# A change to a kernel

A Trainium2 kernel in raw Bass. Each change is traced through the code before it is run; then its result is given, and at the end why.

## The inputs

From the reference program:

~~~python
D_MODEL = 1024
BATCH = 1
SEQ = 128
DEPTH = 2
DEC_BATCH = 1
DEC_SEQ = 512
PAST_LEN = 128
GRID_W = 64
N_HEADS = 8
N_KV = 2
HEAD_DIM = 64
GQA = N_HEADS // N_KV
WINDOW = 128
BLOCK = 128
ATT_SCALE = HEAD_DIM ** -0.5
ROPE_BASE = 10000.0
ROPE_PAIRS = HEAD_DIM // 4
DN_HEADS = 4
DK = 128
DV = 128
DN_CONV = 5
CHUNK = 64
N_DIR = 2
ATT_Q = N_HEADS * HEAD_DIM
ATT_KV = N_KV * HEAD_DIM
DN_QK = DN_HEADS * DK
DN_V = DN_HEADS * DV
DN_CONV_CH = 2 * DN_QK + DN_V
MIX_WIDTH = ATT_Q + DN_V
IN_DIM = ATT_Q + 2 * ATT_KV + DN_CONV_CH + DN_V + 2 * N_DIR * DN_HEADS
SPLIT_POINTS = (ATT_Q, ATT_Q + ATT_KV, ATT_Q + 2 * ATT_KV, ATT_Q + 2 * ATT_KV + DN_CONV_CH,
                ATT_Q + 2 * ATT_KV + DN_CONV_CH + DN_V,
                ATT_Q + 2 * ATT_KV + DN_CONV_CH + DN_V + N_DIR * DN_HEADS)
N_EXPERTS = 16
N_GROUPS = 4
EXPERTS_PER_GROUP = N_EXPERTS // N_GROUPS
TOP_K = 2
D_FF = 512
EPS = 1e-6
kernel_name = "hybrid_swa_gdn_grouped_moe_diffusion_step"
~~~

The reference program's inputs, by name, type and shape:

~~~text
x_prompt: float32 [1, 128, 1024]
x_sample: float32 [1, 512, 1024]
cache_k: float32 [1, 2, 128, 2, 64]
cache_v: float32 [1, 2, 128, 2, 64]
state_dn: float32 [1, 2, 2, 4, 128, 128]
c: float32 [1, 1024]
c_ctx: float32 [1024]
w_ada: float32 [2, 1024, 6144]
b_ada: float32 [2, 6144]
norm_attn: float32 [2, 1024]
norm_ffn: float32 [2, 1024]
w_in: float32 [2, 1024, 2832]
conv_w: float32 [2, 5, 1536]
a_log: float32 [2, 2, 4]
dt_bias: float32 [2, 2, 4]
q_norm: float32 [2, 64]
k_norm: float32 [2, 64]
sink: float32 [2, 8]
o_norm: float32 [2, 128]
w_out: float32 [2, 1024, 1024]
router_w: float32 [1024, 16]
router_bias: float32 [16]
w_gate: float32 [2, 16, 1024, 512]
w_up: float32 [2, 16, 1024, 512]
w_down: float32 [2, 16, 512, 1024]
~~~

## The kernel

This version passes the check below. Parts that the changes do not touch are left out, as marked.

~~~python
from contextlib import ExitStack
import concourse.bass as bass
from concourse import mybir
import math
import numpy as np
ALU = mybir.AluOpType
ACT = mybir.ActivationFunctionType
AX = mybir.AxisListType
F32 = mybir.dt.float32
I32 = mybir.dt.int32
F32R = mybir.dt.float32r
P = 128
# ... lines 13 to 19 stand in the diff
GRID_W = 64
NH, NKV, HD = 8, 2, 64
GQA = NH // NKV
NDIR, DH, DK = 2, 4, 128
# ... lines 24 to 26 left out
ATT_Q, ATT_KV = NH * HD, NKV * HD
# ... lines 28 to 32 left out
NE, NG, EPG = 16, 4, 4
FF = 512
KF = FF // P
EPS = 1e-6
ATT_SCALE = HD ** -0.5
ROPE_BASE, PAIRS = 10000.0, HD // 4
HB = 64
LEVELS = [2, 4, 8, 16, 32]
BF16 = mybir.dt.bfloat16
PIECES, PIECE = 6, 2048
MAXC = 2 * T // P + NE - 1
ZERO = 256
BIG = 1e30
# ... lines 46 to 77 left out
    at, cols, out = 0, {}, []
# ... lines 79 to 83 left out
    return cols, np.ascontiguousarray(np.concatenate(out, axis=1))
# ... lines 85 to 92 left out
class Phase:
    def __init__(self, nc, ctx, name, l=0):
        self.nc, self.ctx, self.name, self.l, self.sems, self.soft = nc, ctx, name, l, [], []
    def sb(self, name, shape, dt=F32):
        return self.ctx.enter_context(self.nc.sbuf_tensor(f"{self.name}_{name}_{self.l}", shape, dt))
    def sem(self, name):
        s = self.ctx.enter_context(self.nc.semaphore(f"{self.name}_{name}_{self.l}"))
        self.sems.append(s)
        return s
# ... lines 102 to 105 left out
    def close(self):
        if self.soft:
            self.nc.gpsimd.dma_reset()
        for run in runs(s.num for s in self.sems):
            self.nc.gpsimd.sem_clear(run)
        self.nc.all_engine_barrier()
class Chain:
    def __init__(self, eng, sem):
        self.eng, self.sem, self.n = eng, sem, 0
    def link(self, ins):
        self.n += 1
        ins.then_inc(self.sem, 1)
        self.eng.wait_ge(self.sem, self.n)
def col(ap, n=P):
    return ap.unsqueeze(2).to_broadcast([ap.shape[0], ap.shape[1], n])
def row(ap, m):
# ... lines 122 to 254 stand in the diff
        src = A.w_in[l:l + 1].rearrange("a (k p) n -> p (a k) n", p=P)
        eng.dma_start(G.first_view, src[:, :, Q0:Q0 + 512]).then_inc(G.q_in, 16)
    if rows:
        for n, dst in enumerate(G.mod_view):
            eng.dma_start(dst, A.mod_rows[l][:, n * D:(n + 1) * D].partition_broadcast(P)).then_inc(G.mod_in, 16)
def x_stats(ph, G, l, act, junk, ready):
    sq, lns = ph.sem("x_sq_done"), ph.sem("x_ln_done")
    for t in range(NT):
        ready(t)
        if t:
            act.wait_ge(sq, t)
        act.activation(junk, G.x[:, t, :], ACT.Square, accum_out=G.rstd[:, l, t:t + 1]).then_inc(sq, 1)
    act.wait_ge(sq, NT)
    act.activation(G.rstd[:, l, :], G.rstd[:, l, :], ACT.Ln, bias=G.eps[:, :], scale=1.0 / D).then_inc(lns, 1)
    act.wait_ge(lns, 1)
    return act.activation(G.rstd[:, l, :], G.rstd[:, l, :], ACT.Exp, scale=-0.5)
class Adaln:
    def __init__(self, ph, G, A, l, which, hi_of, lo_of, rows, junk):
        self.ph, self.G, self.A, self.l, self.which, self.hi_of, self.lo_of = ph, G, A, l, which, hi_of, lo_of
# ... lines 274 to 284 stand in the diff
            act.activation(self.hi_of(t, half), self.turned_half(t, half), ACT.Copy).then_inc(self.act_took, 1)
    def turned_half(self, t, half):
        return self.G.ps[:, 2 * (t % 2) + half, :].rearrange("p (k n) -> p k n", k=4)
# ... lines 288 to 295 stand in the diff
        dve.scalar_tensor_tensor(out=self.rows[:, b, :], in0=G.x[:, t, :], scalar=self.rstd[:, t:t + 1],
                                 in1=self.scale[:, c, :], op0=ALU.mult, op1=ALU.mult).then_inc(self.scaled, 1)
        dve.wait_ge(self.scaled, t + 1)
        dve.tensor_tensor(self.rows[:, b, :], self.rows[:, b, :], self.shift[:, c, :], ALU.add).then_inc(self.h_ready, 1)
# ... lines 300 to 318 left out
def projection_phase(nc, l, A, G, M):
    QKH = NH + NKV
    NQK = 2 * DH
    with ExitStack() as ctx:
        ph = Phase(nc, ctx, "projection", l)
        h_hi = ph.sb("hT_hi", [P, KD, T], F32R)
        KH = KD // 2
        flat = lambda a: a[:, :, :].rearrange("p a b -> p (a b)")
# ... lines 327 to 334 left out
        at = [0]
# ... lines 336 to 338 left out
        ring, raw, cvs, gain = carve(RS, KD, 512), carve(RC, LINE), carve(RC, OUTL), carve(QKH, HD)
        kctx, cwr = carve(ATT_KV), carve(P)[0:NCONV * CT, :]
        spare = M.kv[:, NT * DNV:2 * NT * DNV]
        ada = Adaln(ph, G, A, l, 0, hi_of, lo_of, spare[:, 0:2 * D].rearrange("p (a n) -> p a n", a=2), flat(cvs)[:, 0:D])
        cwT = ph.sb("cwT", [P, NCONV * CT])
        ss, rs = ph.sb("qk_ss", [P, NT, QKH]), ph.sb("qk_rs", [P, NT, QKH])
# ... lines 345 to 355 left out
        loaded = [ph.sem(f"in_loaded{i}") for i in range(RS)]
# ... lines 357 to 359 left out
        s_ = {n: ph.sem(n) for n in names}
# ... lines 361 to 373 left out
        BC = 136
# ... lines 375 to 381 left out
        blocks = [(QG, slice(P * b, P * (b + 1))) for b in range(4)] + [(KVG, slice(BC * b, BC * (b + 1))) for b in range(2)]
        QB, KVB = 4, 2
# ... lines 384 to 386 left out
        def raw_block(n, of=ring):
            g, cols = blocks[n]
            return of[:, g % RS, :, cols]
        def high_block(n):
            g, cols = blocks[n]
            return c_hi[:, (n - CB0) % 2] if CB0 <= n < ZB0 else high_of(g)[:, :, cols]
        def low_block(dve, n):
            dve.wait_ge(s_["w_hi"], n + 1)
            dve.tensor_tensor(raw_block(n, ring_r), raw_block(n), high_block(n).bitcast(F32), ALU.subtract).then_inc(s_["w_lo"], 1)
        with nc.Block() as block:
# ... lines 397 to 404 stand in the diff
                    if g == KVG:
                        sp.wait_ge(ada.h_ready, NT)
# ... lines 407 to 427 left out
            def _(pool):
                pool.memset(raw[:, :, :], 0.0).then_inc(s_["pads"], 1)
# ... lines 430 to 518 left out
            def _(act):
# ... lines 520 to 545 left out
                def high(n):
                    g = blocks[n][0]
                    act.wait_ge(*((G.q_in, 16 * (l + 1)) if g == QG else (loaded[g % RS], landed[g])))
                    if CB0 + 2 <= n < ZB0:
                        act.wait_ge(s_["chan"], n - CB0 - 1)
# ... lines 551 to 561 stand in the diff
                        ada.act_take(act, t + 1)
# ... lines 563 to 628 left out
            def _(dve):
# ... lines 630 to 674 left out
# ... lines 675 to 689 stand in the diff
                        for n in range(QB, CB0):
                            low_block(dve, n)
# ... lines 692 to 739 left out
                for t in range(NT):
# ... lines 741 to 746 stand in the diff
    PER = GQA
    assert PAIRN == PER * NT
    with ExitStack() as ctx:
        ph = Phase(nc, ctx, "mixer", l)
# ... lines 751 to 766 left out
        names = ("chain par_in s_in s_zero yf_zero s_out r_p g_p kq_p x0_p t1_p xx_p yy_p t1l_p yl_p ks_p xz_p qs_p qku_p ds_p "
                 "e_done b_done bl_done n1_done nt_done y0_done qk_done x0_done t1_done x_done y_done yf_done t1l_done yo_done "
# ... lines 769 to 774 stand in the diff
# ... lines 775 to 785 left out
        flat = lambda a: a.rearrange("p h n -> p (h n)")
        half = lambda b: slice(HB * b, HB * (b + 1))
        bank = lambda b: G.ps[:, b, :].rearrange("p (h n) -> p h n", h=DH)
        blocks = lambda b, c=0: G.ps[:, b, 256 * c:256 * (c + 1)].rearrange("p (h n) -> p h n", h=DH)
        with nc.Block() as block:
            @block.sync
            def _(sp):
# ... lines 793 to 807 stand in the diff
                    return pool.tensor_tensor(NTb[:, slot, d], Bt[:, d], row(G.c(f"level{level}_{d}"), DH), ALU.mult)
# ... lines 809 to 835 left out
            def _(pe):
# ... lines 837 to 864 left out
                def values(n):
# ... lines 866 to 869 left out
                    for i, x in enumerate(run):
                        for kv in range(NKV):
                            v = (vctx[:, half(kv)] if x == NT else
                                 G.qkv[:, x, ATT_Q + ATT_KV + kv * HD:ATT_Q + ATT_KV + (kv + 1) * HD])
                            mm = pe.matmul(G.ps[half(kv), 6, 0:P], v, pT[:, kv, i * P:(i + 1) * P],
                                           start=(i == 0), stop=(i == len(run) - 1))
                    mm.then_inc(s_["pv_p"], 1)
                def next_scores(n):
# ... lines 878 to 883 stand in the diff
                    mm.then_inc(s_[sem], 1)
                def eight(b, c, lhsT, rhs, sem):
# ... lines 886 to 974 left out
            def _(act):
# ... lines 976 to 983 left out
                def take(n):
# ... lines 985 to 990 stand in the diff
                        act.wait_ge(s_["r_p"], at(s, d))
                        for h in range(DH):
                            ins = act.activation(E[:, d, h, :], G.ps[:, d, h * P:(h + 1) * P], ACT.Exp,
                                                 bias=M.bias[:, d, tt[d], h:h + 1])
# ... lines 995 to 1026 left out
            def _(dve):
# ... lines 1028 to 1032 left out
                def stats(n):
# ... lines 1034 to 1043 left out
                                                     op0=ALU.mult, op1=ALU.min))
# ... lines 1045 to 1050 stand in the diff
                    for kv in range(NKV):
                        ins = dve.tensor_scalar(pr[:, kv, 0:nk], pr[:, kv, 0:nk], rden[:, kv:kv + 1], None, ALU.mult)
# ... lines 1053 to 1128 left out
def tail_phase(nc, l, A, G, M, R):
    with ExitStack() as ctx:
# ... lines 1131 to 1137 stand in the diff
        mT, hT = G.qkvT[:, 0:DH, 0:T], G.qkvT[:, DH:DH + KD, 0:T]
        def pool_of(buffer):
            flat, at = buffer, [0]
            def take(*shape):
                at[0] += math.prod(shape)
                view = flat[:, at[0] - math.prod(shape):at[0]]
                if len(shape) == 1:
                    return view
                names = "abcd"[:len(shape)]
                return view.rearrange(f"p ({' '.join(names)}) -> p {' '.join(names)}", **dict(zip(names, shape)))
# ... lines 1148 to 1150 left out
        of_qkv = pool_of(G.qkv[:, :, :].rearrange("p t n -> p (t n)"))
# ... lines 1152 to 1159 stand in the diff
        mrow, mcol = of_k(P)[0:4 * KD, :], of_k(4 * KD)
        lg, sc = of_q(NT, NE), of_q(NT, NE)
        bi, slot, tmp2 = (of_k(NT, NE) for _ in range(3))
# ... lines 1163 to 1167 left out
        ge = ph.sb("ge", [P, 2 * NT, MAXC + 1])
# ... lines 1169 to 1179 stand in the diff
        s_ = {n: ph.sem(n) for n in names}
        with nc.Block() as block:
            @block.sync
            def _(sp):
# ... lines 1184 to 1197 left out
# ... lines 1198 to 1206 stand in the diff
                    sp.dma_start(R.raw[:, j, :], piece_of(A, l, 0, j)).then_inc(s_["raw_in"], 16)
# ... lines 1208 to 1215 stand in the diff
                pool.tensor_tensor(rows[:, b, :], rows[:, b, :], rstd[:, t:t + 1].to_broadcast([P, D]), ALU.mult).then_inc(s_["scaled"], 1)
                pool.wait_ge(s_["scaled"], NT + 1)
                pool.tensor_tensor(rows[:, b, :], rows[:, b, :], shift[:, 1, :], ALU.add).then_inc(s_["h_ready"], 1)
            @block.tensor
            def _(pe):
# ... lines 1221 to 1243 left out
                def logits(t, h):
                    pe.wait_ge(s_["x_took"], 2 * t + h + 1)
                    out = G.ps[:, BM, 0:NE] if t == NT - 1 else G.ps[:, BL, t * NE:(t + 1) * NE]
                    for k in range(4 * h, 4 * h + 4):
# ... lines 1248 to 1256 stand in the diff
                pe.transpose(G.ps[:, BL, 0:4 * KD], mrow[:, :], G.c("ident")[0:4 * KD, 0:4 * KD]).then_inc(s_["mrow_p"], 1)
# ... lines 1258 to 1268 left out
                for r in range(NR):
# ... lines 1270 to 1281 left out
                        pe.wait_ge(s_["rwc_done"], 1)
# ... lines 1283 to 1289 stand in the diff
                pe.wait_ge(s_["sel_ready"], 1)
                for t in range(NT):
                    mm = pe.matmul(G.ps[0:NE, BX + 1, 0:1], sel[:, t, :], G.onesb[:, 0:1], start=(t == 0), stop=(t == NT - 1))
                mm.then_inc(s_["cnt_p"], 1)
                for t in range(NT):
                    for u in range(t + 1):
# ... lines 1296 to 1306 stand in the diff
                                   start=(i == 0), stop=(i == 2 * NT - 1))
                mm.then_inc(s_["idx_p"], 1)
            @block.scalar
            def _(act):
# ... lines 1311 to 1319 left out
                def store(t):
                    act.wait_ge(s_["h_ready"], t + 1)
                    act.dma_start(A.h_table[t * P:(t + 1) * P, :], rows[:, t % 3, :]).then_inc(s_[f"h_out{t % 3}"], 16)
                act.activation(sqb, M.o[:, :, :], ACT.Square).then_inc(s_["sq_done"], 1)
                act.wait_ge(s_["ss_done"], 1)
                act.activation(rs[:, :, :], ss[:, :, :], ACT.Ln).then_inc(s_["ln_done"], 1)
                act.wait_ge(s_["ln_done"], 1)
# ... lines 1327 to 1334 stand in the diff
                    if h == 0 and t + 1 < NT:
# ... lines 1336 to 1350 left out
                act.activation(warm[:, 1:2], G.eps[:, :], ACT.Sigmoid)
# ... lines 1352 to 1361 stand in the diff
            def _(dve):
# ... lines 1363 to 1420 left out
                for r in range(NR):
# ... lines 1422 to 1427 left out
                    if h == 0 and t:
# ... lines 1429 to 1436 stand in the diff
                dve.wait_ge(s_["xt_p"], NR)
                dve.tensor_copy(hT[:, 4:8, last * P:T], G.ps[:, BX + 1, :].rearrange("p (k n) -> p k n", k=4)).then_inc(s_["x_took"], 1)
# ... lines 1439 to 1491 left out
                ch.link(dve.tensor_tensor(den[:, :], R.gates[:, 0, :], R.gates[:, 1, :], ALU.add))
# ... lines 1493 to 1500 stand in the diff
        ph = Phase(nc, ctx, "expert", l)
        raw = R.raw
        w_hi = ph.sb("w_hi", [P, PIECES, PIECE], F32R)
# ... lines 1504 to 1511 left out
        warm = ph.sb("warm", [P, 1])
# ... lines 1513 to 1538 left out
            def _(sp):
                with sp.Fori(0, NE - 1) as e:
                    for j in range(PIECES):
                        sp.wait_ge(w_lo_done, e * PIECES + (j + 1))
                        sp.dma_start(raw[:, j, :], piece_of(A, l, e + 1, j)).then_inc(raw_in[j], 16)
                if l + 1 < DEPTH:
                    sp.wait_ge(w_lo_done, (NE - 1) * PIECES + 4)
                    load_first(sp, A, G, l + 1, True, True)
                sp.wait_ge(w_lo_done, (NE - 1) * PIECES + 5)
                sp.dma_start(G.gate_view, A.mod_rows[l][:, 5 * D:6 * D].partition_broadcast(P)).then_inc(G.gate_in, 16)
# ... lines 1549 to 1628 left out
                def take(k):
                    act.wait_ge(xt_p, k + 2)
                    act.wait_ge(u_p, k + 1)
                    act.activation(x_hi[:, :], turned, ACT.Copy).then_inc(x_hi_done, 1)
# ... lines 1633 to 1679 left out
                def take(k):
                    dve.wait_ge(x_hi_done, k + 1)
                    dve.tensor_tensor(x_lo[:, :], turned, x_hi[:, :].bitcast(F32), ALU.subtract).then_inc(x_lo_done, 1)
# ... lines 1683 to 1718 left out
        ph = Phase(nc, ctx, "combine", l)
        yy = ph.sb("yy", [P, NT, 2, D])
        gate = G.gate_view
        junk = ph.sb("x_squares", [P, D])
        got = [ph.dma_sem(G.soft[f"y_got{t}"]) for t in range(NT)]
        first, both, gated, added, x_out = (ph.sem(n) for n in ("first", "both", "gated", "added", "x_out"))
        with nc.Block() as block:
            @block.sync
            def _(sp):
                if l + 1 == DEPTH:
                    for t in range(NT):
                        dst = A.y_prompt[0] if t == 0 else A.y_sample[0][(t - 1) * P:t * P, :]
                        sp.wait_ge(added, t + 1)
                        sp.dma_start(dst, G.x[:, t, :]).then_inc(x_out, 16)
                    sp.wait_ge(x_out, 16 * NT)
            @block.gpsimd
            def _(pool):
                for t in range(NT):
                    for n in range(2):
                        pool.indirect_dma_start(out=yy[:, t, n, :], out_offset=None, in_=A.y_table,
                                                in_offset=bass.IndirectOffsetOnAxis(ap=R.slots[:, n, t:t + 1], axis=0))\
                            .then_inc(got[t], 16)
                for t in range(NT):
                    pool.wait_ge(got[t], 32)
            @block.scalar
            def _(act):
                load_ln_exp(act)
                for t in range(NT):
                    act.wait_ge(got[t], 32)
                    act.activation(yy[:, t, 0, :], yy[:, t, 0, :], ACT.Copy, scale=R.gates[:, 0, t:t + 1]).then_inc(first, 1)
                if l + 1 < DEPTH:
                    x_stats(ph, G, l + 1, act, junk[:, :], lambda t: act.wait_ge(added, t + 1))
# ... lines 1751 to 1765 left out
def build(nc, A, const_cols, n_const, layers=DEPTH):
    with ExitStack() as top:
        def sb(name, shape, dt=F32, ctx=top):
            return ctx.enter_context(nc.sbuf_tensor(name, shape, dt))
        G = Names()
        G.ps = top.enter_context(nc.psum_tensor("ps", [P, 8, 512], F32))
        G.const = sb("consts_sb", [P, n_const])
        G.c = lambda name: G.const[:, const_cols[name][0]:const_cols[name][1]]
        G.x = sb("x_sb", [P, NT, D])
        G.eps, G.lnq = sb("eps", [P, 1]), sb("lnq", [P, 1])
        G.zero = sb("zero", [P, ZERO])
        G.eyeb, G.maskb = sb("eye_bf", [P, P], BF16), sb("mask_bf", [P, 2, P], BF16)
        G.onesb, G.beforeb = sb("ones_bf", [P, P], BF16), sb("before_bf", [P, P], BF16)
        def rounded(name, shape):
            with nc.sbuf_tensor(name, shape, F32R) as t:
                return t
        G.raw_r = rounded("shared_r", [P, PIECES * PIECE])
        G.raw = sb("shared", [P, PIECES * PIECE])
# ... lines 1784 to 1789 left out
        G.carve = carve
        G.first_view = carve(0, (KD, 512))
        G.mod_view = [carve(KD * 512 + n * 2 * D, (2, D)) for n in range(2)]
        G.gate_view = carve(4 * PIECE, (2, D))
# ... lines 1794 to 1807 stand in the diff
                R.slots = sb(f"slots_{l}", [P, 2, NT], I32, ctx=moe)
# ... lines 1809 to 1814 left out
                with ExitStack() as mixer:
# ... lines 1816 to 1821 left out
                    M = Names()
# ... lines 1823 to 1845 left out
    cols, consts = constants()
# ... lines 1847 to 1852 left out
    args["consts"] = nc.dram_tensor("in_consts", consts.shape, F32, kind="ExternalInput").ap()
    for name, shape in _OUTS:
        args[name] = nc.dram_tensor("out_" + name, shape, F32, kind="ExternalOutput").ap()
    A = Names()
    (A.x_prompt, A.x_sample, A.cache_k, A.cache_v, A.state_dn, A.c, A.c_ctx, A.w_ada, A.b_ada, A.norm_attn, A.norm_ffn,
     A.w_in, A.conv_w, A.a_log, A.dt_bias, A.q_norm, A.k_norm, A.sink, A.o_norm, A.w_out, A.router_w, A.router_bias,
     A.w_gate, A.w_up, A.w_down) = [args[name] for name in _INS]
    A.consts = args["consts"]
    A.y_prompt, A.y_sample, A.new_k, A.new_v, A.new_state = [args[name] for name, _ in _OUTS]
# ... lines 1862 to 1864 left out
~~~

## The check

Each version is built for the chip and then run in the instruction-level simulator with its race detector on. The run must end, and the outputs must be finite and agree with the reference within bounds. A version can fail by a data race, a semaphore race, a deadlock, NaN or inf, wrong values, a read of memory that it has not written, or a refusal by the build. The simulator fills memory that was never written with NaN and refuses most reads of bytes that still belong to an earlier tile. The race detector takes semaphore waits and drains, with what follows from them, as order. Queue order serves between TensorE's matmuls and transposes, except in the row-tile case below; on another engine it does not order a compute instruction's write after an earlier compute instruction's read, whatever the distance. It also counts as data races, when nothing orders them, two engines on one PSUM bank and 32-partition quadrant, reads included; two matmuls from different row tiles of one tiling mode into one bank and quadrant; and two Pool instructions in which different Q7 cores both read or both write the same 16 partitions, the cores being counted from each operand's start partition. A wait on an engine's compute instruction covers its earlier compute instructions. Most reads of SBUF or PSUM bytes last written under another tensor's name are refused, padding included.

## Change 1, to the kernel above

~~~diff
--- before.py
+++ after.py
@@ -13,7 +13,6 @@
 D = 1024
 KD = D // P
 DEPTH = 2
-SETUP_LAYERS = (0,)
 SEQ, DEC_SEQ, PAST = 128, 512, 128
 NT = (SEQ + DEC_SEQ) // P
 T = NT * P
@@ -122,133 +121,107 @@
     return ap.unsqueeze(1).to_broadcast([ap.shape[0], m, ap.shape[1]])
 def load_ln_exp(act):
     act.add_instruction(mybir.InstLoadActFuncSet(name=act.bass.get_next_instruction_name(), act_func_set_id=LN_EXP_SET))
-class Modulation:
-    ROUNDS, COLS, STRIP = 3, 2048, 32
-    def __init__(self, ph, G, A, l, slots, banks, tag, gains=None, rows=None):
-        self.G, self.A, self.l, self.ring, self.slots, self.banks = G, A, l, slots, len(slots), banks
-        self.rows = ph.sb(tag + "mod", [P, self.ROUNDS, 512]) if rows is None else rows
-        self.bias = ph.sb(tag + "ada_bias", [P, self.ROUNDS, 512])
-        self.gains = ph.sb(tag + "gains", [P, 512])[:, :] if gains is None else gains
-        self.loaded = [ph.sem(f"{tag}ada_loaded{i}") for i in range(self.slots)]
-        self.cleared, self.small_in = ph.sem(tag + "ada_cleared"), ph.sem(tag + "ada_small_in")
-        self.item_done, self.row_ready, self.rows_out = (ph.sem(tag + n) for n in ("ada_item", "mod_ready", "mod_out"))
+class FirstRows:
+    COLS, STRIP = 2048, 32
+    def __init__(self, ph, G, A, bank):
+        self.G, self.A, self.bank = G, A, bank
+        self.ring = ph.sb("ada_ring", [P, KD, self.COLS])
+        self.rows, self.bias, self.gains = (ph.sb(n, [P, 512]) for n in ("mod", "ada_bias", "gains"))
+        self.loaded = [ph.sem(f"ada_loaded{k}") for k in range(KD)]
+        self.cleared, self.small_in, self.rows_p, self.row_ready, self.rows_out = (
+            ph.sem(n) for n in ("ada_cleared", "ada_small_in", "ada_rows", "mod_ready", "mod_out"))
     def clear(self, pool):
-        pool.memset(self.bias[:, :, :], 0.0).then_inc(self.cleared, 1)
+        pool.memset(self.bias[:, :], 0.0).then_inc(self.cleared, 1)
         pool.memset(self.gains[:, :], 0.0).then_inc(self.cleared, 1)
     def load_small(self, eng):
-        A, l = self.A, self.l
+        A = self.A
         eng.wait_ge(self.cleared, 2)
-        bias = A.b_ada[l:l + 1, :].rearrange("a (r j n) -> a r j n", j=4, n=512)
         for j in range(4):
-            eng.dma_start(self.bias[self.STRIP * j:self.STRIP * j + 2, :, :],
-                          bias[:, :, j, :].to_broadcast([2, self.ROUNDS, 512])).then_inc(self.small_in, 16)
-            gain = (A.norm_ffn, A.norm_attn)[j // 2]
-            eng.dma_start(self.gains[self.STRIP * j:self.STRIP * j + 2, :],
-                          gain[l:l + 1, (j % 2) * 512:(j % 2 + 1) * 512].to_broadcast([2, 512])).then_inc(self.small_in, 16)
-    def load(self, eng, n):
-        r, k = n // KD, n % KD
-        if n >= self.slots:
-            eng.wait_ge(self.item_done, n - self.slots + 1)
-        eng.dma_start(self.ring[n % self.slots], self.A.w_ada[self.l, k * P:(k + 1) * P, r * self.COLS:(r + 1) * self.COLS])\
-           .then_inc(self.loaded[n % self.slots], 16)
-    def pe_item(self, pe, n):
-        r, k, slot = n // KD, n % KD, n % self.slots
-        pe.wait_ge(self.loaded[slot], 16 * (n // self.slots + 1))
-        if k == 0 and r >= len(self.banks):
-            pe.wait_ge(self.row_ready, (1, 3, 4)[r - len(self.banks)])
-        bank = self.banks[r % len(self.banks)]
+            at = slice(self.STRIP * j, self.STRIP * j + 2)
+            eng.dma_start(self.bias[at, :], A.b_ada[0:1, j * 512:(j + 1) * 512].to_broadcast([2, 512])).then_inc(self.small_in, 16)
+            if j >= 2:
+                eng.dma_start(self.gains[at, :], A.norm_attn[0:1, (j - 2) * 512:(j - 1) * 512].to_broadcast([2, 512])).then_inc(self.small_in, 16)
+    def load(self, eng, k):
+        eng.dma_start(self.ring[:, k, :], self.A.w_ada[0, k * P:(k + 1) * P, 0:self.COLS]).then_inc(self.loaded[k], 16)
+    def products(self, pe):
+        for k in range(KD):
+            pe.wait_ge(self.loaded[k], 16)
+            for j in range(4):
+                at = self.STRIP * j
+                mm = pe.matmul(self.G.ps[at:at + self.STRIP, self.bank, :], self.G.condT[:, k, :], self.ring[:, k, j * 512:(j + 1) * 512],
+                               start=(k == 0), stop=(k == KD - 1))
+        mm.then_inc(self.rows_p, 1)
+    def dve_rows(self, dve):
+        dve.wait_ge(self.small_in, 16 * 6)
+        dve.wait_ge(self.rows_p, 1)
+        dve.tensor_tensor(self.rows[:, :], self.G.ps[:, self.bank, :], self.bias[:, :], ALU.add).then_inc(self.row_ready, 1)
+        dve.wait_ge(self.row_ready, 1)
+        dve.scalar_tensor_tensor(out=self.rows[64:P, :], in0=self.rows[64:P, :], scalar=1.0, in1=self.gains[64:P, :],
+                                 op0=ALU.add, op1=ALU.mult).then_inc(self.row_ready, 1)
+    def store(self, eng):
+        eng.wait_ge(self.row_ready, 2)
         for j in range(4):
-            at = self.STRIP * j
-            mm = pe.matmul(self.G.ps[at:at + self.STRIP, bank, :], self.G.condT[:, k, :], self.ring[slot][:, j * 512:(j + 1) * 512],
-                           start=(k == 0), stop=(k == KD - 1))
-        mm.then_inc(self.item_done, 1)
-    def dve_row(self, dve, r):
-        if r == 0:
-            dve.wait_ge(self.small_in, 16 * 8)
-        dve.wait_ge(self.item_done, (r + 1) * KD)
-        dve.tensor_tensor(self.rows[:, r, :], self.G.ps[:, self.banks[r % len(self.banks)], :], self.bias[:, r, :],
-                          ALU.add).then_inc(self.row_ready, 1)
-        part = {0: slice(64, P), 2: slice(0, 64)}.get(r)
-        if part:
-            dve.wait_ge(self.row_ready, r + 1 + (r == 2))
-            dve.scalar_tensor_tensor(out=self.rows[part, r, :], in0=self.rows[part, r, :], scalar=1.0,
-                                     in1=self.gains[part, :], op0=ALU.add, op1=ALU.mult).then_inc(self.row_ready, 1)
-    READY = 5
-    def store(self, eng):
-        eng.wait_ge(self.row_ready, self.READY)
-        dst = self.A.mod_rows[self.l].rearrange("c (r j n) -> c r j n", j=4, n=512)
-        for j in range(4):
-            eng.dma_start(dst[:, :, j, :], self.rows[self.STRIP * j:self.STRIP * j + 2, :, :]).then_inc(self.rows_out, 16)
+            eng.dma_start(self.A.mod_rows[0][:, j * 512:(j + 1) * 512],
+                          self.rows[self.STRIP * j:self.STRIP * j + 2, :]).then_inc(self.rows_out, 16)
         eng.wait_ge(self.rows_out, 16 * 4)
-def setup_phase(nc, A, G, layers):
+def setup_phase(nc, A, G):
     with ExitStack() as ctx:
         ph = Phase(nc, ctx, "setup")
         crow = ph.sb("crow", [2 * KD, P])
         csig = ph.sb("csig", [2 * KD, P])
-        rings = [ph.sb(f"m{l}_ada_ring", [P, 5, Modulation.COLS]) for l in layers]
-        mods = [Modulation(ph, G, A, l, [ring[:, i, :] for i in range(5)], (2 + 2 * l, 3 + 2 * l), f"m{l}_")
-                for l, ring in zip(layers, rings)]
+        junk = ph.sb("x_squares", [P, D])
+        first = FirstRows(ph, G, A, 2)
         const_in, c_in, x_in = ph.sem("const_in"), ph.sem("c_in"), ph.sem("x_in")
         act_c, pe_c, cond_ready = ph.sem("act_c"), ph.sem("pe_c"), ph.sem("cond_ready")
-        NITEM = Modulation.ROUNDS * KD
-        blocks = ExitStack()
-        block = blocks.enter_context(nc.Block())
-        @block.sync
-        def _(sp):
-            sp.dma_start(crow[0:KD, :], A.c_ctx.rearrange("(k p) -> k p", p=P)).then_inc(c_in, 16)
-            sp.dma_start(crow[KD:2 * KD, :], A.c.rearrange("a (k p) -> (a k) p", p=P)).then_inc(c_in, 16)
-            sp.dma_start(G.c("ident"), A.consts[:, G.const_cols["ident"][0]:G.const_cols["ident"][1]]).then_inc(const_in, 16)
-            for m in mods:
-                for n in range(NITEM):
-                    m.load(sp, n)
-            sp.dma_start(G.x[:, 0, :], A.x_prompt[0]).then_inc(x_in, 16)
-            sp.dma_start(G.x[:, 1:NT, :], A.x_sample[0].rearrange("(t p) n -> p t n", p=P)).then_inc(x_in, 16)
-            rest = G.const_cols["ident"][1]
-            sp.dma_start(G.const[:, rest:], A.consts[:, rest:]).then_inc(const_in, 16)
-            load_first(sp, A, G, 0, True, False)
-            sp.wait_ge(x_in, 32)
-            sp.wait_ge(const_in, 32)
-        @block.gpsimd
-        def _(pool):
-            for m in mods:
-                m.clear(pool)
-        @block.scalar
-        def _(act):
-            act.wait_ge(c_in, 32)
-            act.activation(csig[:, :], crow[:, :], ACT.Silu).then_inc(act_c, 1)
-            load_ln_exp(act)
-            for m in mods:
-                m.load_small(act)
-            for m in mods:
-                m.store(act)
-        @block.tensor
-        def _(pe):
-            pe.wait_ge(const_in, 16)
-            pe.wait_ge(act_c, 1)
-            pe.transpose(G.ps[:, 0, 0:2 * KD], csig[:, :], G.c("ident")[0:2 * KD, 0:2 * KD]).then_inc(pe_c, 1)
-            pe.wait_ge(cond_ready, 4)
-            for m in mods:
-                for n in range(NITEM):
-                    m.pe_item(pe, n)
-        @block.vector
-        def _(dve):
-            dve.memset(G.zero[:, :], 0.0)
-            dve.memset(G.eps[:, :], EPS).then_inc(cond_ready, 1)
-            dve.memset(G.lnq[:, :], -0.5 * float(np.log(DK))).then_inc(cond_ready, 1)
-            dve.memset(G.condT[:, :, :], 0.0).then_inc(cond_ready, 1)
-            dve.wait_ge(pe_c, 1)
-            dve.wait_ge(cond_ready, 3)
-            dve.tensor_copy(G.condT[:, :, 0:2], G.ps[:, 0, 0:2 * KD].rearrange("p (c k) -> p k c", c=2)).then_inc(cond_ready, 1)
-            for m in mods:
-                for r in range(Modulation.ROUNDS):
-                    m.dve_row(dve, r)
-            dve.wait_ge(const_in, 32)
-            dve.tensor_copy(G.eyeb[:, :], G.c("ident"))
-            dve.tensor_copy(G.onesb[:, :], G.c("ones"))
-            dve.tensor_copy(G.beforeb[:, :], G.c("before"))
-            for d, tri in ((0, "upper"), (1, "lower")):
-                dve.tensor_scalar(G.maskb[:, d, :], G.c(tri), 1.0, BIG, ALU.subtract, ALU.mult)
-        blocks.close()
+        with nc.Block() as block:
+            @block.sync
+            def _(sp):
+                sp.dma_start(crow[0:KD, :], A.c_ctx.rearrange("(k p) -> k p", p=P)).then_inc(c_in, 16)
+                sp.dma_start(crow[KD:2 * KD, :], A.c.rearrange("a (k p) -> (a k) p", p=P)).then_inc(c_in, 16)
+                sp.dma_start(G.c("ident"), A.consts[:, G.const_cols["ident"][0]:G.const_cols["ident"][1]]).then_inc(const_in, 16)
+                for k in range(KD):
+                    first.load(sp, k)
+                sp.dma_start(G.x[:, 0, :], A.x_prompt[0]).then_inc(x_in, 16)
+                sp.dma_start(G.x[:, 1:NT, :], A.x_sample[0].rearrange("(t p) n -> p t n", p=P)).then_inc(x_in, 16)
+                load_first(sp, A, G, 0, True, False)
+                rest = G.const_cols["ident"][1]
+                sp.dma_start(G.const[:, rest:], A.consts[:, rest:]).then_inc(const_in, 16)
+            @block.gpsimd
+            def _(pool):
+                first.clear(pool)
+            @block.scalar
+            def _(act):
+                act.wait_ge(c_in, 32)
+                act.activation(csig[:, :], crow[:, :], ACT.Silu).then_inc(act_c, 1)
+                load_ln_exp(act)
+                first.load_small(act)
+                first.store(act)
+                load_first(act, A, G, 0, False, True)
+                act.wait_ge(cond_ready, 1)
+                x_stats(ph, G, 0, act, junk[:, :], lambda t: act.wait_ge(x_in, 32))
+            @block.tensor
+            def _(pe):
+                pe.wait_ge(const_in, 16)
+                pe.wait_ge(act_c, 1)
+                pe.transpose(G.ps[:, 0, 0:2 * KD], csig[:, :], G.c("ident")[0:2 * KD, 0:2 * KD]).then_inc(pe_c, 1)
+                pe.wait_ge(cond_ready, 4)
+                first.products(pe)
+            @block.vector
+            def _(dve):
+                dve.memset(G.eps[:, :], EPS).then_inc(cond_ready, 1)
+                dve.memset(G.lnq[:, :], -0.5 * float(np.log(DK))).then_inc(cond_ready, 1)
+                dve.memset(G.condT[:, :, :], 0.0).then_inc(cond_ready, 1)
+                dve.memset(G.zero[:, :], 0.0)
+                dve.wait_ge(pe_c, 1)
+                dve.wait_ge(cond_ready, 3)
+                dve.tensor_copy(G.condT[:, :, 0:2], G.ps[:, 0, 0:2 * KD].rearrange("p (c k) -> p k c", c=2)).then_inc(cond_ready, 1)
+                first.dve_rows(dve)
+                dve.wait_ge(const_in, 32)
+                dve.tensor_copy(G.eyeb[:, :], G.c("ident"))
+                dve.tensor_copy(G.onesb[:, :], G.c("ones"))
+                dve.tensor_copy(G.beforeb[:, :], G.c("before"))
+                for d, tri in ((0, "upper"), (1, "lower")):
+                    dve.tensor_scalar(G.maskb[:, d, :], G.c(tri), 1.0, BIG, ALU.subtract, ALU.mult)
         ph.close()
 def load_first(eng, A, G, l, queries, rows):
     if queries:
@@ -274,11 +247,8 @@
         self.shift, self.scale = G.mod_view
         self.rows, self.nrow, self.junk = rows, rows.shape[1], junk
         self.rstd = G.rstd[:, l, :]
-        self.rs = ph.sem("rstd_ready")
         self.scaled, self.h_ready = ph.sem("h_scaled"), ph.sem("h_ready")
         self.turned, self.act_took, self.dve_took = ph.sem("h_turned"), ph.sem("act_took"), ph.sem("dve_took")
-    def act_stats(self, act):
-        x_stats(self.ph, self.G, self.l, act, self.junk, lambda t: None).then_inc(self.rs, 1)
     def act_take(self, act, t):
         for half in range(2):
             act.wait_ge(self.turned, 2 * t + half + 1)
@@ -288,8 +258,6 @@
     def dve_tile(self, dve, t):
         G, c, b = self.G, int(t > 0), t % self.nrow
         if t == 0:
-            if self.l in SETUP_LAYERS:
-                dve.wait_ge(self.rs, 1)
             dve.wait_ge(G.mod_in, 32 * (self.l + 1))
         if t >= self.nrow:
             dve.wait_ge(self.turned, 2 * (t - self.nrow) + 2)
@@ -397,8 +365,6 @@
             @block.sync
             def _(sp):
                 src = A.w_in[l:l + 1].rearrange("a (k p) n -> p (a k) n", p=P)
-                if l in SETUP_LAYERS:
-                    load_first(sp, A, G, l, False, True)
                 for g, slices in enumerate(groups):
                     if g == QG:
                         continue
@@ -551,11 +517,8 @@
                     elif n >= ZB0:
                         act.wait_ge(s_["chan"], CT - 4 + (n - ZB0) + 1)
                     act.activation(high_block(n), raw_block(n), ACT.Copy).then_inc(s_["w_hi"], 1)
-                if l in SETUP_LAYERS:
-                    ada.act_stats(act)
-                else:
-                    for n in range(QB):
-                        high(n)
+                for n in range(QB):
+                    high(n)
                 ada.act_take(act, 0)
                 for t in range(NT):
                     if t + 1 < NT:
@@ -675,15 +638,9 @@
                 def normalize(ct):
                     dve.wait_ge(s_["rn_done"], ct + 1)
                     dve.tensor_tensor(G.qkvT[:, ct, :], G.qkvT[:, ct, :], rn, ALU.mult).then_inc(s_["normed"], 1)
-                if l in SETUP_LAYERS:
-                    dve.wait_ge(G.q_in, 16 * (l + 1))
-                    for n in range(QB):
-                        dve.tensor_copy(high_block(n), raw_block(n)).then_inc(s_["w_hi"], 1)
-                    for n in range(QB):
-                        low_block(dve, n)
                 for t in range(NT):
                     ada.dve_tile(dve, t)
-                    if t == 0 and l not in SETUP_LAYERS:
+                    if t == 0:
                         for n in range(QB):
                             low_block(dve, n)
                     if t == NT - 1:
@@ -741,6 +698,85 @@
                     dve.wait_ge(s_["kt_p"], t + 1)
                     dve.tensor_copy(M.krow[:, t, :], G.ps[:, t % 2, :]).then_inc(s_["k_taken"], 1)
         ph.close()
+class Units:
+    STRIP, N = 32, 128
+    NU = 6 * D // 512
+    def __init__(self, ph, G, A, l):
+        self.G, self.A, self.l = G, A, l
+        self.todo = [(l, u) for u in range(4, self.NU)] + [(l + 1, u) for u in range(4) if l + 1 < DEPTH]
+        self.left = G.qkv[:, :, 0:512]
+        flat = G.qkvT[:, 2 * DH:3 * DH, :].rearrange("p a n -> p (a n)")
+        self.right = flat[:, 0:(KD - NT) * 512].rearrange("p (k n) -> p k n", n=512)
+        at = (KD - NT) * 512
+        self.bias = flat[0:DEPTH * self.NU, at:at + 512]
+        self.scales = [c for c in self.todo if c[1] in (2, 3, 8, 9)]
+        self.gains = flat[:, at + 512:at + 512 + len(self.scales) * self.N].rearrange("p (a n) -> p a n", n=self.N)
+        self.rows = ph.sb("mod", [P, 2, self.N])
+        self.cleared, self.small_in, self.loaded, self.done, self.ready, self.out = (
+            ph.sem(n) for n in ("ada_cleared", "ada_small_in", "ada_in", "ada_done", "mod_ready", "mod_out"))
+    def bank(self, j=None):
+        return self.G.ps[:, 7, 0:self.N] if j is None else self.G.ps[self.STRIP * j:self.STRIP * (j + 1), 7, 0:self.N]
+    def clear(self, pool):
+        pool.memset(self.gains, 0.0).then_inc(self.cleared, 1)
+    def load_small(self, sp):
+        A = self.A
+        sp.dma_start(self.bias, A.b_ada.rearrange("l (u n) -> (l u) n", n=512)).then_inc(self.small_in, 16)
+        sp.wait_ge(self.cleared, 1)
+        for i, (l, u) in enumerate(self.scales):
+            gain, at = (A.norm_attn, (u - 2) * 512) if u < 4 else (A.norm_ffn, (u - 8) * 512)
+            for c in range(2):
+                sp.dma_start(self.gains[c:P:self.STRIP, i, :],
+                             gain[l:l + 1, at:at + 512].rearrange("a (j n) -> (a j) n", n=self.N)).then_inc(self.small_in, 16)
+    def load(self, sp, i):
+        l, u = self.todo[i]
+        src = self.A.w_ada[l].rearrange("(k p) n -> p k n", p=P)[:, :, u * 512:(u + 1) * 512]
+        sp.dma_start(self.left, src[:, 0:NT, :]).then_inc(self.loaded, 16)
+        sp.dma_start(self.right, src[:, NT:KD, :]).then_inc(self.loaded, 16)
+    def store(self, sp, i):
+        l, u = self.todo[i]
+        for c in range(2):
+            sp.dma_start(self.A.mod_rows[l][c:c + 1, u * 512:(u + 1) * 512].rearrange("a (j n) -> (a j) n", n=self.N),
+                         self.rows[c:P:self.STRIP, i % 2, :]).then_inc(self.out, 16)
+    def all_transfers(self, sp):
+        for i in range(len(self.todo)):
+            if i:
+                sp.wait_ge(self.done, i)
+                self.load(sp, i)
+                sp.wait_ge(self.ready, i)
+                self.store(sp, i - 1)
+        sp.wait_ge(self.ready, len(self.todo))
+        self.store(sp, len(self.todo) - 1)
+        sp.wait_ge(self.out, 32 * len(self.todo))
+    def of_pair(self, n):
+        return n - 1 if 0 < n <= len(self.todo) else None
+    def products(self, pe, n):
+        i = self.of_pair(n)
+        if i is None:
+            return
+        l, u = self.todo[i]
+        pe.wait_ge(self.loaded, 32 * (i + 1))
+        for k in range(KD):
+            piece = self.left[:, k, :] if k < NT else self.right[:, k - NT, :]
+            for j in range(4):
+                pe.matmul(self.bank(j), self.G.condT[:, k, :], piece[:, j * self.N:(j + 1) * self.N], start=(k == 0), stop=False)
+        pe.wait_ge(self.small_in, 16 * (1 + 2 * len(self.scales)))
+        at, rows = l * self.NU + u, DEPTH * self.NU
+        for j in range(4):
+            mm = pe.matmul(self.bank(j), self.G.c("ident")[0:rows, at:at + 1].to_broadcast([rows, self.STRIP]),
+                           self.bias[:, j * self.N:(j + 1) * self.N], start=False, stop=True)
+        mm.then_inc(self.done, 1)
+    def take(self, dve, n):
+        i = self.of_pair(n)
+        if i is None:
+            return
+        if i >= 2:
+            dve.wait_ge(self.out, 32 * (i - 1))
+        dve.wait_ge(self.done, i + 1)
+        if self.todo[i] in self.scales:
+            dve.scalar_tensor_tensor(out=self.rows[:, i % 2, :], in0=self.bank(), scalar=1.0, in1=self.gains[:, self.scales.index(self.todo[i]), :],
+                                     op0=ALU.add, op1=ALU.mult).then_inc(self.ready, 1)
+        else:
+            dve.tensor_copy(self.rows[:, i % 2, :], self.bank()).then_inc(self.ready, 1)
 def mixer_phase(nc, l, A, G, M):
     LV = len(LEVELS)
     PAIRN = NT * GQA
@@ -769,6 +805,7 @@
                  "z_done u2_done w_done oz_done o2_done sg_done st_done o_done "
                  "sc_p stats exp_done norm_done pt_p pt_taken pv_p out_done").split()
         s_ = {n: ph.sem(n) for n in names}
+        units = Units(ph, G, A, l)
         def tiles(s):
             return (0, 0) if s == 0 else (s, NT - s)
         def at(s, d):
@@ -793,15 +830,16 @@
                 sp.dma_start(sinks[:, :], A.sink[l:l + 1, :].to_broadcast([P, NH])).then_inc(s_["par_in"], 16)
                 sp.dma_start(vctx[:, :], A.cache_v[0, l:l + 1].rearrange("a s k d -> (a s) (k d)")).then_inc(s_["par_in"], 16)
                 sp.dma_start(S[:, 1], A.state_dn[0, l:l + 1].rearrange("a d h k v -> k (a d) h v")).then_inc(s_["s_in"], 16)
-                if l == 0:
-                    dst = A.y_table.rearrange("(p c) n -> p (c n)", p=P).rearrange("p (m n) -> p m n", n=ZERO)
-                    sp.dma_start(dst, G.zero[:, :].unsqueeze(1).to_broadcast([P, MAXC * D // ZERO, ZERO])).then_inc(G.y_zero, 16)
+                units.load(sp, 0)
+                units.load_small(sp)
+                units.all_transfers(sp)
                 sp.wait_ge(G.y_zero, 16)
                 sp.wait_ge(s_["st_done"], at(0, 1))
                 sp.dma_start(A.new_state[0, l:l + 1].rearrange("a d h k v -> k (a d) h v"), S[:, 0]).then_inc(s_["s_out"], 16)
                 sp.wait_ge(s_["s_out"], 16)
             @block.gpsimd
             def _(pool):
+                units.clear(pool)
                 pool.memset(S[:, 0], 0.0).then_inc(s_["s_zero"], 1)
                 pool.memset(YF[:, :, :, :], 0.0).then_inc(s_["yf_zero"], 1)
                 def masked(slot, d, level):
@@ -878,6 +916,7 @@
                     if n:
                         values(n - 1)
                     scores(n)
+                    units.products(pe, n)
                 def four(b, lhsT, rhs, sem):
                     for h in range(DH):
                         mm = pe.matmul(G.ps[:, b, h * P:(h + 1) * P], lhsT(h), rhs(h), start=True, stop=True)
@@ -985,6 +1024,9 @@
                     nk = len(pair(n)[2]) * P
                     act.wait_ge(s_["pt_p"], n + 1)
                     act.activation(pT[:, :, 0:nk], G.ps[:, 6:8, 0:nk], ACT.Copy).then_inc(s_["pt_taken"], 1)
+                if l == 0:
+                    dst = A.y_table.rearrange("(p c) n -> p (c n)", p=P).rearrange("p (m n) -> p m n", n=ZERO)
+                    act.dma_start(dst, G.zero[:, :].unsqueeze(1).to_broadcast([P, MAXC * D // ZERO, ZERO])).then_inc(G.y_zero, 16)
                 for s in range(NT):
                     tt, n0 = tiles(s), s * PER
                     for d in range(2):
@@ -1045,6 +1087,7 @@
                     dve.tensor_tensor(sx[:, :], nm[:, :], sink[:, j, :], ALU.add).then_inc(s_["stats"], 1)
                 def norm(n):
                     nk = len(pair(n)[2]) * P
+                    units.take(dve, n)
                     dve.wait_ge(s_["exp_done"], n + 1)
                     ch.link(dve.tensor_tensor(rden[:, :], rsum[:, :], es[:, :], ALU.add))
                     ch.link(dve.reciprocal(rden[:, :], rden[:, :]))
@@ -1131,7 +1174,7 @@
         ph = Phase(nc, ctx, "tail", l)
         KA = ATT_Q // P
         NR = 2 * NT
-        BM, BL, BO, NOB, BN, BX = 0, 1, 2, 3, 5, 6
+        BM, BL, BO, NOB, BX = 0, 1, 2, 3, 6
         wo, gate, tmp, gain = (G.carve(a, s) for a, s in ((0, (KD, D)), (KD * D, (2, D)), ((KD + 2) * D, (2, 512)), ((KD + 3) * D, (DK,))))
         rows = M.kv[:, 0:3 * D].rearrange("p (b n) -> p b n", n=D)
         sqb = M.kv[:, 0:NT * DNV].rearrange("p (t n) -> p t n", n=DNV)
@@ -1152,8 +1195,8 @@
         shift = of_q(2, D)
         scale = ph.sb("scale2", [P, 2, D])
         ss, rs = ph.sb("o_ss", [P, NT, DH]), ph.sb("o_rs", [P, NT, DH])
-        slot_a, onep = of_qkv(2 * D), of_qkv(NT * P).bitcast(BF16).rearrange("p (i n) -> p i n", n=P)
-        junk, gains, warm = of_qkv(512), of_qkv(512), ph.sb("warm", [P, 2])
+        onep = of_qkv(NT * P).bitcast(BF16).rearrange("p (i n) -> p i n", n=P)
+        junk, warm = of_qkv(512), ph.sb("warm", [P, 2])
         ss2, ms, lnv, rstd = ph.sb("x_ss", [P, NT, 2]), ph.sb("x_ms", [P, NT]), ph.sb("x_ln", [P, NT]), ph.sb("x_rstd", [P, NT])
         rw, rwc = of_k(KD, NE), of_q(2, KD, NE)
         rb, brow = ph.sb("rb", [P, NE]), of_q(NT, NE)
@@ -1169,11 +1212,6 @@
         onec = ph.sb("chunk_hot", [P, 2 * NT, MAXC], BF16)
         cidx, pp = ph.sb("chunk_of", [P, 2 * NT]), ph.sb("place_of", [P, 2 * NT])
         tokc = ph.sb("token_hot", [P, 2 * NT, 2, MAXC], BF16)
-        nxt = None
-        if l + 1 < DEPTH and l + 1 not in SETUP_LAYERS:
-            slots = [slot_a, M.kv[:, 3 * D:5 * D]]
-            nxt = Modulation(ph, G, A, l + 1, slots, (BN,), "m_", gains, G.z[:, 0:3, :])
-        NITEM = Modulation.ROUNDS * KD
         names = ("wa_in wd_in gain_in gate_in mrow_in row2_in rt_in raw_in h_out0 h_out1 h_out2 chain sq_done ss_done ln_done rs_done z_done mix_ready turned "
                  "m_took out_p mul_done x_done xt_p x_took x_sq ms_done lnx rstd_done scaled h_ready mrow_p mcol_done rwc_done "
                  "brow_p brow_done logit_p lg_done sig_done sel_ready cnt_p pos_p nch_done base_p hot_done idx_p tables").split()
@@ -1198,9 +1236,6 @@
                 sp.dma_start(gate, A.mod_rows[l][:, 2 * D:3 * D].partition_broadcast(P)).then_inc(s_["gate_in"], 16)
                 sp.dma_start(shift, A.mod_rows[l][:, 3 * D:4 * D].partition_broadcast(P)).then_inc(s_["row2_in"], 16)
                 sp.dma_start(scale[:, :, :], A.mod_rows[l][:, 4 * D:5 * D].partition_broadcast(P)).then_inc(s_["row2_in"], 16)
-                if nxt:
-                    for n in range(NITEM - 2):
-                        nxt.load(sp, n)
                 sp.wait_ge(s_["out_p"], NR)
                 sp.wait_ge(s_["x_done"], NR)
                 for j in range(PIECES):
@@ -1208,8 +1243,6 @@
                 sp.wait_ge(s_["raw_in"], 16 * PIECES)
             @block.gpsimd
             def _(pool):
-                if nxt:
-                    nxt.clear(pool)
                 t, b = NT - 1, (NT - 1) % 3
                 pool.wait_ge(s_["scaled"], NT)
                 pool.wait_ge(s_["rstd_done"], NT)
@@ -1248,9 +1281,6 @@
                         mm = pe.matmul(out, hT[:, k, t * P:(t + 1) * P], rwc[:, int(t > 0), k, :], start=(k == 0), stop=(k == KD - 1))
                     if h:
                         mm.then_inc(s_["logit_p"], 1)
-                def items(a, b):
-                    for n in range(a, b) if nxt else ():
-                        nxt.pe_item(pe, n)
                 pe.wait_ge(s_["wa_in"], 32)
                 part(0, True)
                 pe.wait_ge(s_["mrow_in"], 64)
@@ -1283,7 +1313,6 @@
                     if r % 2 and r >= 3:
                         logits((r - 3) // 2, 0)
                         logits((r - 3) // 2, 1)
-                    items(2 * r, 2 * r + 2)
                 logits(NT - 1, 0)
                 x_turn(NR - 1)
                 logits(NT - 1, 1)
@@ -1296,11 +1325,9 @@
                         mm = pe.matmul(G.ps[:, BX, t * NE:(t + 1) * NE], (G.onesb if u < t else G.beforeb)[:, :], sel[:, u, :],
                                        start=(u == 0), stop=(u == t))
                 mm.then_inc(s_["pos_p"], 1)
-                items(2 * NR, NITEM - 2)
                 pe.wait_ge(s_["nch_done"], 1)
                 pe.matmul(G.ps[:, BX + 1, 32:32 + NE + 1], nch[:, 0:1].to_broadcast([NE, P]), G.c("before")[0:NE, 0:NE + 1],
                           start=True, stop=True).then_inc(s_["base_p"], 1)
-                items(NITEM - 2, NITEM)
                 pe.wait_ge(s_["hot_done"], 1)
                 for i in range(2 * NT):
                     mm = pe.matmul(G.ps[:, BO, 0:2 * MAXC], onep[:, i, :], tokc[:, i].rearrange("p a c -> p (a c)"),
@@ -1327,8 +1354,6 @@
                 act.activation(rs[:, :, :], rs[:, :, :], ACT.Exp, scale=-0.5).then_inc(s_["rs_done"], 1)
                 act.activation(G.z[:, :, :], G.z[:, :, :], ACT.Silu).then_inc(s_["z_done"], 1)
                 load_ln_exp(act)
-                if nxt:
-                    nxt.load_small(act)
                 take_m(0)
                 for r in range(NR):
                     t, h = r // 2, r % 2
@@ -1352,10 +1377,6 @@
                 act.wait_ge(s_["lg_done"], 2)
                 act.activation(sc[:, :, :], lg[:, :, :], ACT.Sigmoid).then_inc(s_["sig_done"], 1)
                 store(NT - 1)
-                if nxt:
-                    for n in range(NITEM - 2, NITEM):
-                        nxt.load(act, n)
-                    nxt.store(act)
                 for b in range(3):
                     act.wait_ge(s_[f"h_out{b}"], 16 * len(range(b, NT, 3)))
             @block.vector
@@ -1429,8 +1450,6 @@
                         if t == 1:
                             dve.wait_ge(s_["row2_in"], 32)
                         h_rows(t - 1)
-                    if nxt and r in (3, 7):
-                        nxt.dve_row(dve, r // 4)
                 last = NT - 1
                 dve.wait_ge(s_[f"h_out{last % 3}"], 16)
                 dve.tensor_tensor(rows[:, last % 3, :], G.x[:, last, :], scale[:, 1, :], ALU.mult).then_inc(s_["scaled"], 1)
@@ -1493,8 +1512,6 @@
                 ch.link(dve.reciprocal(den[:, :], den[:, :]))
                 for n in range(2):
                     ch.link(dve.tensor_tensor(R.gates[:, n, :], R.gates[:, n, :], den[:, :], ALU.mult))
-                if nxt:
-                    nxt.dve_row(dve, Modulation.ROUNDS - 1)
         ph.close()
 def expert_phase(nc, l, A, G, R):
     with ExitStack() as ctx:
@@ -1794,14 +1811,14 @@
         G.rstd = sb("rstd", [P, layers, NT])
         G.q_in, G.mod_in, G.gate_in = (top.enter_context(nc.semaphore(n)) for n in ("first_weights_in", "first_rows_in", "gate_rows_in"))
         G.y_zero = top.enter_context(nc.semaphore("y_zero"))
-        G.condT = sb("condT", [P, KD, Modulation.STRIP])
+        G.condT = sb("condT", [P, KD, FirstRows.STRIP])
         G.const_cols = const_cols
         G.soft = {n: top.enter_context(nc.semaphore(n)) for n in
                   ["gathered"] + [f"y_got{t}" for t in range(NT)]}
         A.mod_rows = [nc.dram_tensor(f"mod_rows{l}", [2, 6 * D], F32, kind="Internal").ap() for l in range(layers)]
         A.h_table = nc.dram_tensor("h_table", [T, D], F32, kind="Internal").ap()
         A.y_table = nc.dram_tensor("y_table", [MAXC * P, D], F32, kind="Internal").ap()
-        setup_phase(nc, A, G, SETUP_LAYERS)
+        setup_phase(nc, A, G)
         for l in range(layers):
             with ExitStack() as moe:
                 R = Names()
~~~

### Trace

1. Hunks in order.
 - `SETUP_LAYERS` goes, and so do its branches.
 - `FirstRows` replaces `Modulation` in setup: one SBUF ring [P, 8, 2048], PSUM bank 2, semaphores `ada_loaded0..7`, `ada_cleared`, `ada_small_in`, `ada_rows`, `mod_ready`, `mod_out`.
 - `setup_phase`: sp loads lose their slot waits, the rest of the constants follows, act stores the rows, loads `mod_view` and runs `x_stats`.
 - `Adaln` loses `rs`; the projection uses `high(n)` for both layers.
 - `Units` is new in the mixer: `G.qkv[:, :, 0:512]`, `G.qkvT[:, 8:12]`, PSUM bank 7 columns 0:128, `rows` with two slots, six semaphores.
 - The `y_table` zeroing moves from sp to act.
 - Tail: `nxt`, `BN`, `slot_a`, `gains` and `items` go.
 - `condT` takes its width from `FirstRows.STRIP`, still 32.

2. `FirstRows` products. k = 0 has start on each of four 32-partition strips of bank 2; k = 7 stops. Each strip is its own quadrant, so one start does not clear another strip. condT is [128, 32] per k, with columns 2..31 zero from the memset, so all 128 rows of the bank are written before `dve_rows` reads them. `mm.then_inc(self.rows_p, 1)` sits on the last matmul, and matmuls finish in program order. Small loads number 4 + 2 = 6, matching `16 * 6`. The gains scalar op has every operand at partition 64. This closes.

3. Rows to `mod_view`. `store` waits `row_ready` 2 and then `rows_out` 64 before `load_first(act, ..., False, True)` reads columns 0..2047 of `mod_rows[0]`; the four stores write exactly 4 × 512. `mod_in` reaches 32 for l = 0, and `dve.wait_ge(G.mod_in, 32 * (self.l + 1))` consumes it.

4. `x_stats` in setup. act waits `cond_ready` 1, which is the `eps` memset, the first increment on the DVE; x is held by `x_in` 32, the total of both loads. `rstd` then crosses the phase barrier to `dve_tile`, so losing `rs` costs nothing.

5. Constants in setup. sp issues `G.c("ident")` with `const_in` +16. Then come eight `first.load(sp, k)` calls, which now contain no wait, two x loads, `load_first`, and the rest of the constants with `const_in` +16 as well. PE does `pe.wait_ge(const_in, 16)` before the transpose that reads ident. Question: can the second DMA's increments meet that wait?
 Before the change, `load` contained `eng.wait_ge(self.item_done, n - self.slots + 1)`. `item_done` comes from PE matmuls that follow PE's `const_in` wait, so the rest could not be issued until that wait had passed. After the change sp has no wait between the two issues, and both DMAs may be in flight together.
 The Trainium skill on DMA says each of up to 16 engines posts its own +1, that completion is not FIFO per issuing engine, and that two DMAs in flight on one semaphore can fill each other's count. So 16 can mix increments from both transfers, and the wait at 16 is not tied to ident. Nothing later on PE closes it: `act_c` comes from `c_in`, and `cond_ready` 4 comes after the transpose. The finding stands: a wait that different increments can meet.

6. Projection. For l = 0, `high(0..3)` waits `G.q_in` 16 and increments `w_hi` in order; `low_block` waits n + 1. `mod_view` and `first_view` lie at separate carve offsets, 0..4095 and from 4096. This closes on the printed lines.

7. `Units` space and values. For l = 0 there are 12 items and 4 scales: 1536 + 512 + 4·128 = 2560 = 4·640, which fits if qkvT rows are T wide or wider. `gains` is cleared by Pool, and `sp.wait_ge(self.cleared, 1)` orders the gain DMAs. Bias covers 24 rows; the last matmul uses K = 24 with ident column l·12 + u, at most 23, and start=False adds to set bits. Whether hidden mixer lines still need qkv columns 0:512 or the v tiles cannot be read; the printed `values` uses columns from 640 up.

8. Bank 7. `products(n)` follows `values(n - 1)`, which uses pT written by act's `take(n - 1)`, the reader of banks 6:8. `take` on the DVE precedes the normalization of pair n, after which the transposes of pair n follow. The bank of `scores` is left out, so a clash there is neither shown nor ruled out.

9. `Units` loads. Item i waits `loaded` 32(i+1); load i is issued after `done` ≥ i, and products i−1 had already waited for 32i. Each wait takes the full total, so it is clean. The PE's wait depends only on sp, and sp's `done` wait only on earlier products; `ready` i comes from `norm(i)`. No cycle is seen for i = 0, 1, 6 or 11.

10. `Units` stores. `take(i)` for i ≥ 2 writes slot i % 2 after `dve.wait_ge(self.out, 32 * (i - 1))`, meant to cover stores 0..i−2.
 At i = 2 the wait is 32, meant for store 0. sp at trip 1 issues store 0; at trip 2 it waits `done` 2, issues load 2, waits `ready` 2 and issues store 1, with no wait on `out`. `take(1)` gives `ready` 2 before `take(2)`, so store 1 can be in flight at that wait. Both stores increment `out`, up to 64, and a mixture can reach 32 while store 0 still reads slot 0. At i = 6 (160) and i = 11 (320) the same holds. Only the final `32 * len(self.todo)` is a full total. This is a second fault of the same kind.

11. `y_zero`. `G.zero` is set in setup and the barrier precedes its read; sp still waits `y_zero` 16, which persists for l = 1. In the tail, every printed `nxt` use went with its definition, and `item_done` waits went with their increments.

12. Weighing. The earliest fault is `const_in` in setup, present on every build of this code; `out` in the mixer repeats the pattern. Both are counts that another DMA's increments can satisfy, so a semaphore race is expected before any data damage. The remaining doubt is whether the detector treats DMAs of one queue as ordered; the passing code's separate semaphores (`h_out0..2`, `raw_in[j]`) suggest it does not. The forecast is a semaphore race.

Verdict before the run: it fails with a semaphore race (chance of passing: 21 in 100).

### Result

The version failed with a semaphore race.

~~~text
SemaphoreRace: SP (I-66) increments semaphore 123:setup_const_in_0 from 16 to 32 and is not ordered after PE (I-113)'s wait for it >= 16, which can be met by SP (I-54) (incremented it to 16) and also by this update: on hardware the wait may pass after either.
~~~

## Trying a fix

Step 5 found this: SP (I-54) is the ident load, SP (I-66) the load of the remaining constants, and PE (I-113) the wait for `const_in` >= 16. Step 10's shared `out` count is the same slip and needs one semaphore per slot.

~~~diff
--- before.py
+++ after.py
@@ -172,5 +172,5 @@
         junk = ph.sb("x_squares", [P, D])
         first = FirstRows(ph, G, A, 2)
-        const_in, c_in, x_in = ph.sem("const_in"), ph.sem("c_in"), ph.sem("x_in")
+        ident_in, const_in, c_in, x_in = (ph.sem(n) for n in ("ident_in", "const_in", "c_in", "x_in"))
         act_c, pe_c, cond_ready = ph.sem("act_c"), ph.sem("pe_c"), ph.sem("cond_ready")
         with nc.Block() as block:
@@ -179,5 +179,5 @@
                 sp.dma_start(crow[0:KD, :], A.c_ctx.rearrange("(k p) -> k p", p=P)).then_inc(c_in, 16)
                 sp.dma_start(crow[KD:2 * KD, :], A.c.rearrange("a (k p) -> (a k) p", p=P)).then_inc(c_in, 16)
-                sp.dma_start(G.c("ident"), A.consts[:, G.const_cols["ident"][0]:G.const_cols["ident"][1]]).then_inc(const_in, 16)
+                sp.dma_start(G.c("ident"), A.consts[:, G.const_cols["ident"][0]:G.const_cols["ident"][1]]).then_inc(ident_in, 16)
                 for k in range(KD):
                     first.load(sp, k)
@@ -202,5 +202,5 @@
             @block.tensor
             def _(pe):
-                pe.wait_ge(const_in, 16)
+                pe.wait_ge(ident_in, 16)
                 pe.wait_ge(act_c, 1)
                 pe.transpose(G.ps[:, 0, 0:2 * KD], csig[:, :], G.c("ident")[0:2 * KD, 0:2 * KD]).then_inc(pe_c, 1)
@@ -217,5 +217,6 @@
                 dve.tensor_copy(G.condT[:, :, 0:2], G.ps[:, 0, 0:2 * KD].rearrange("p (c k) -> p k c", c=2)).then_inc(cond_ready, 1)
                 first.dve_rows(dve)
-                dve.wait_ge(const_in, 32)
+                dve.wait_ge(ident_in, 16)
+                dve.wait_ge(const_in, 16)
                 dve.tensor_copy(G.eyeb[:, :], G.c("ident"))
                 dve.tensor_copy(G.onesb[:, :], G.c("ones"))
@@ -713,6 +714,7 @@
         self.gains = flat[:, at + 512:at + 512 + len(self.scales) * self.N].rearrange("p (a n) -> p a n", n=self.N)
         self.rows = ph.sb("mod", [P, 2, self.N])
-        self.cleared, self.small_in, self.loaded, self.done, self.ready, self.out = (
-            ph.sem(n) for n in ("ada_cleared", "ada_small_in", "ada_in", "ada_done", "mod_ready", "mod_out"))
+        self.cleared, self.small_in, self.loaded, self.done, self.ready = (
+            ph.sem(n) for n in ("ada_cleared", "ada_small_in", "ada_in", "ada_done", "mod_ready"))
+        self.out = [ph.sem(f"mod_out{b}") for b in range(2)]
     def bank(self, j=None):
         return self.G.ps[:, 7, 0:self.N] if j is None else self.G.ps[self.STRIP * j:self.STRIP * (j + 1), 7, 0:self.N]
@@ -737,5 +739,5 @@
         for c in range(2):
             sp.dma_start(self.A.mod_rows[l][c:c + 1, u * 512:(u + 1) * 512].rearrange("a (j n) -> (a j) n", n=self.N),
-                         self.rows[c:P:self.STRIP, i % 2, :]).then_inc(self.out, 16)
+                         self.rows[c:P:self.STRIP, i % 2, :]).then_inc(self.out[i % 2], 16)
     def all_transfers(self, sp):
         for i in range(len(self.todo)):
@@ -747,5 +749,6 @@
         sp.wait_ge(self.ready, len(self.todo))
         self.store(sp, len(self.todo) - 1)
-        sp.wait_ge(self.out, 32 * len(self.todo))
+        for b in range(2):
+            sp.wait_ge(self.out[b], 32 * len(range(b, len(self.todo), 2)))
     def of_pair(self, n):
         return n - 1 if 0 < n <= len(self.todo) else None
@@ -771,5 +774,5 @@
             return
         if i >= 2:
-            dve.wait_ge(self.out, 32 * (i - 1))
+            dve.wait_ge(self.out[i % 2], 32 * (i // 2))
         dve.wait_ge(self.done, i + 1)
         if self.todo[i] in self.scales:
~~~

Each early wait now takes the full total issued so far on its semaphore: 16 for ident, and 32 * (i // 2) for the slot, whose next store follows `take(i)` through `ready`. The final slot totals are 192 each for 12 items and 128 each for 8. Two more semaphores exist at a time at most. The risk is a hidden fault in the mixer, in bank 7, the 24-row bias matmul or the reused qkv space, whose other uses are left out. Chance of passing: 66 in 100.

The patched version passed the check.

The run shows that the reported race is gone and that no further fault stops the check; the patched version was not run on a chip. The patch cures both races and drops no part of the change. No run tested the `out` hunks alone. The forecast's "Two more semaphores exist at a time at most" is a loose bound: setup gains `ident_in` and the mixer one `out` semaphore, in different phases, so it is one more at a time.

## Why change 1 failed

The rule comes from the message and from the Trainium skill on DMA: up to 16 engines each post their own +1, so two DMAs in flight on one semaphore can fill each other's count. The skill reports stale partitions on trn2 from this, so a chip could transpose with part of ident missing (not run).

The passing kernel was protected by the slot wait in `load`: with 5 slots, load 5 needed a matmul that follows PE's wait, so the rest of the constants could not be issued before it.

The trace in hindsight. The forecast before the first run was right. Step 5 decided it, including the lost `item_done` protection. One detail is turned round: step 6 gives the carve offsets in the wrong order, since `first_view` is `carve(0, (KD, 512))`, 0..4095, and `mod_view` starts at `KD * 512`, 4096; its conclusion that they are separate holds. Step 12's doubt, whether DMAs of one queue count as ordered, is settled for the increments of this pair: the message treats the increments of these two sp DMAs on one semaphore as unordered.

Step 10's second fault recounts: `take(2)` waited for 32 of `out` while stores 0 and 1 could bring 64. The failing run stopped before reporting it, and no run had it as the only fault. In the patched version `self.out[i % 2]` with `32 * (i // 2)` counts only the stores of one slot.

Steps 7 and 8 left the use of `G.qkv` columns 0:512 and the bank of `scores` open on left-out lines; the pass shows no such fault in the simulator.

To carry over. When a change removes waits between two DMAs that increment one semaphore, check whether a wait for the first one's count was protected only by the second being issued later. Such a wait is safe when the increments that it does not count are ordered after the wait, or after the increments that it counts; otherwise it does not identify which DMA has landed.
